# A change to a kernel

A Trainium2 kernel in raw Bass. Each change is traced through the code before it is run; then its result is given, and at the end why.

## The inputs

From the reference program:

~~~python
D_MODEL = 2048
BATCH = 1
SEQ = 256
DEPTH = 1
MEM_LEN = 256
MEM_HEADS = 4
MEM_HEAD_DIM = D_MODEL // MEM_HEADS
BLOCK_Q = 128
SB_HEADS = 8
SB_HEAD_DIM = D_MODEL // 16
SB_WIDTH = SB_HEADS * SB_HEAD_DIM
DIFF_HEADS = 8
DIFF_V_DIM = D_MODEL // 16
DIFF_QK_DIM = DIFF_V_DIM // 2
DIFF_Q_WIDTH = DIFF_HEADS * 2 * DIFF_QK_DIM
DIFF_WIDTH = DIFF_HEADS * DIFF_V_DIM
MIX_WIDTH = SB_WIDTH + DIFF_WIDTH
IN_SPLITS = (SB_WIDTH, SB_WIDTH, SB_WIDTH, DIFF_Q_WIDTH, DIFF_Q_WIDTH, DIFF_WIDTH)
IN_WIDTH = sum(IN_SPLITS)
ROPE_DIM = DIFF_QK_DIM // 4
ROPE_THETA = 500000.0
PEER_HEADS = 8
N_KEYS = 128
N_EXPERTS = N_KEYS * N_KEYS
PEER_TOPK = 16
PEER_QUERY_DIM = 256
PEER_HALF = PEER_QUERY_DIM // 2
PEER_TOKEN_BLOCK = 128
LN_EPS = 1e-5
RMS_EPS = 1e-6
DEEPNORM_ALPHA = (2 * DEPTH) ** 0.25
DEEPNORM_BETA = (8 * DEPTH) ** -0.25
kernel_name = "hybrid_stickbreak_diffattn_peer_deepnorm"
_drawn_inputs = setup_inputs
def setup_inputs(seed: int = 0) -> dict:
    key = jax.random.key(seed)
    ks = jax.random.split(key, 24)
    f32 = jnp.float32
    beta = DEEPNORM_BETA
    nrm = lambda k, shape: jax.random.normal(k, shape, dtype=f32)
    col_scale = jnp.concatenate([jnp.ones((2 * SB_WIDTH,), f32), beta * jnp.ones((SB_WIDTH,), f32),
                                 jnp.ones((2 * DIFF_Q_WIDTH,), f32), beta * jnp.ones((DIFF_WIDTH,), f32)])
    mkv_scale = jnp.concatenate([jnp.ones((D_MODEL,), f32), beta * jnp.ones((D_MODEL,), f32)])
    return {
        "x": nrm(ks[0], (BATCH, SEQ, D_MODEL)),
        "mem": nrm(ks[1], (BATCH, MEM_LEN, D_MODEL)),
        "w_in": nrm(ks[2], (DEPTH, D_MODEL, IN_WIDTH)) * (D_MODEL ** -0.5) * col_scale,
        "sb_norm_gain": 1.0 + 0.02 * nrm(ks[3], (DEPTH, SB_HEADS, SB_HEAD_DIM)),
        "df_lambda": 0.1 * nrm(ks[4], (DEPTH, 4, DIFF_QK_DIM)),
        "df_subln_gain": 1.0 + 0.02 * nrm(ks[5], (DEPTH, DIFF_V_DIM)),
        "w_o": nrm(ks[6], (DEPTH, MIX_WIDTH, D_MODEL)) * (MIX_WIDTH ** -0.5) * beta,
        "ln1_gain": 1.0 + 0.02 * nrm(ks[7], (DEPTH, D_MODEL)),
        "ln1_bias": 0.02 * nrm(ks[8], (DEPTH, D_MODEL)),
        "w_mq": nrm(ks[9], (DEPTH, D_MODEL, D_MODEL)) * (D_MODEL ** -0.5),
        "w_mkv": nrm(ks[10], (DEPTH, D_MODEL, 2 * D_MODEL)) * (D_MODEL ** -0.5) * mkv_scale,
        "w_mo": nrm(ks[11], (DEPTH, D_MODEL, D_MODEL)) * (D_MODEL ** -0.5) * beta,
        "ln2_gain": 1.0 + 0.02 * nrm(ks[12], (DEPTH, D_MODEL)),
        "ln2_bias": 0.02 * nrm(ks[13], (DEPTH, D_MODEL)),
        "w_pq": nrm(ks[14], (DEPTH, D_MODEL, PEER_HEADS * PEER_QUERY_DIM)) * (D_MODEL ** -0.5),
        "peer_sub_keys": nrm(ks[15], (DEPTH, 2, N_KEYS, PEER_HALF)) * (PEER_HALF ** -0.5),
        "peer_u": nrm(ks[16], (DEPTH, N_EXPERTS, D_MODEL)) * (D_MODEL ** -0.5),
        "peer_v": nrm(ks[17], (DEPTH, N_EXPERTS, D_MODEL)) * beta,
        "ln3_gain": 1.0 + 0.02 * nrm(ks[18], (DEPTH, D_MODEL)),
        "ln3_bias": 0.02 * nrm(ks[19], (DEPTH, D_MODEL)),
    }
def setup_inputs(seed=0):
    import zlib
    import numpy as np
    out = dict(_drawn_inputs(seed))
    spreads = {}
    factors = {'df_lambda': 3.234,
     'ln3_gain': 23.036,
     'ln3_bias': 23.541,
     'df_subln_gain': 2.676,
     'sb_norm_gain': 2.927}
    for name, (base, spread) in spreads.items():
        noise = np.random.default_rng([zlib.crc32(name.encode()), seed]).standard_normal(out[name].shape)
        drawn = base * np.exp(spread * noise) if base else spread * noise
        out[name] = __import__('jax').numpy.asarray(drawn.astype(out[name].dtype))
    for name, factor in factors.items():
        out[name] = (out[name] * factor).astype(out[name].dtype)
    return out
~~~

## The kernel

This version passes the check below. Parts that the changes do not touch are left out, as marked.

~~~python
import math
from collections import namedtuple
from contextlib import ExitStack
import concourse.bass as bass
from concourse import mybir
F32 = mybir.dt.float32
F32R = mybir.dt.float32r
U32 = mybir.dt.uint32
ALU = mybir.AluOpType
ACT = mybir.ActivationFunctionType
AX_X = mybir.AxisListType.X
P = 128
BANK = 512
# ... lines 14 to 19 left out
class Steps:
    def __init__(self, eng, sem):
        self.eng, self.sem, self.base, self.n = eng, sem, 0, 0
# ... lines 23 to 27 left out
    def enter(self, i, per):
        self.start, self.per = self.base + self.n, per
        self.base, self.n = self.start + i * per, 0
    def leave(self, times):
        assert self.n == self.per, (self.n, self.per)
        self.base, self.n = self.start + times * self.per, 0
def layer_program(nc, x, mem, w_in, sb_gain, df_lambda, df_gain, w_o, ln1_g, ln1_b, w_mq, w_mkv,
                  w_mo, ln2_g, ln2_b, w_pq, sub_keys, peer_u, peer_v, ln3_g, ln3_b, rope, out):
    D = x.shape[2]
    NT = x.shape[1] // P
    T = NT * P
    KB = D // P
    SK = 2
    NS = KB // SK
    NP = D // BANK
    SBH, DH = sb_gain.shape[1], sb_gain.shape[2]
# ... lines 44 to 47 left out
    NKEY = sub_keys.shape[2]
# ... lines 49 to 51 left out
    SB_SCALE, DF_SCALE, M_SCALE = DH ** -0.5, QD ** -0.5, (D // MH) ** -0.5
    assert (P, T, KB, NP) == (DH, 2 * P, 16, 4) and NKEY == P and PH == SBH == 8
    x_rows = x[0].rearrange("(t p) n -> p t n", p=P)
    mem_rows = mem[0].rearrange("(t p) n -> p t n", p=P)
# ... lines 56 to 61 stand in the diff
        def sb(name, cols, dt=F32):
            return ctx.enter_context(nc.sbuf_tensor(name, [P, cols], dt))
        def sem(name):
            return ctx.enter_context(nc.semaphore(name))
        RC = NT * D
        RAW, SPLIT = 8, 4
        SC = SK * BANK
        base = -(-nc.sbuf_base // 32) * 32
        TEMPS = 5632
        MASKS = 3 * P + T
        arena = sb("arena", 7 * RC + (RAW + 2 * SPLIT) * SC + TEMPS + MASKS + SBW)
# ... lines 73 to 80 stand in the diff
        ring = at("weight_ring", 0, RING)
        ta = at("temps", TA, TEMPS)
        ta_parts = at("temp_parts", TA, TEMPS, F32R)
        masks = at("masks", TA + TEMPS, MASKS)
        sbg = at("sb_gains", TA + TEMPS + MASKS, SBW)
        mask_parts = at("mask_parts", TA + TEMPS, MASKS, F32R)
        sbg_parts = at("sb_gain_parts", TA + TEMPS + MASKS, SBW, F32R)
        before, neg_after, neg_ones = [masks[:, n * P:(n + 1) * P] for n in range(3)]
# ... lines 89 to 92 left out
        def rows(r):
            return r[:, :].rearrange("p (t n) -> p t n", t=NT)
        def parts(hi, lo):
            return [[r[:, k * T:(k + 1) * T] for k in range(KB)] for r in (hi, lo)]
        def mixed_rest(k):
            kind, b, hh = k // SBH, k % SBH // 2, k % 2
# ... lines 99 to 110 left out
        x_in, mkT, x2 = rows(r5), blocks(r5), rows(r5)
        mem_in, mv, key_scores = rows(r6), rows(r6), rows(r6)
        def slots(r, n, first=0):
            return [r[:, (first + s) * SC:(first + s + 1) * SC] for s in range(n)]
        raw, w_hi, w_lo = slots(ring, RAW), slots(split_ring, SPLIT), slots(split_ring, SPLIT, SPLIT)
        UW = KB // 2 * P
        US = 3
# ... lines 118 to 132 stand in the diff
        v_hi, v_lo = [[parts_at] + [r5_parts[:, 2 * HALF + n * QTR:2 * HALF + (n + 1) * QTR]] +
                      [p3[:, (4 + 2 * s + n) * QTR:(5 + 2 * s + n) * QTR] for s in range(2)]
                      for n, parts_at in enumerate((mask_parts[:, 0:QTR], sbg_parts[:, SBW - QTR:SBW]))]
# ... lines 136 to 148 stand in the diff
        keysT = sb("keysT", 2 * NKEY)
        iota = sb("iota", TOPK)
        small = sb("small", 128)
# ... lines 152 to 157 stand in the diff
        k_st = ta[:, 0:512]
        df_st = ta[:, 512:1536].rearrange("p (t q c) -> p t q c", t=NT, q=2)
        ZC = 3 * P
        e_z = [ta[:, 1536 + n * ZC:1536 + (n + 1) * ZC] for n in range(2)]
        sp_z = [ta[:, 2304 + n * ZC:2304 + (n + 1) * ZC] for n in range(2)]
        sb_n = ta[:, 1536:2048].rearrange("p (b c) -> p b c", b=4)
# ... lines 164 to 195 left out
        ps = ctx.enter_context(nc.psum_tensor("ps", [P, 8, BANK], F32))
        def bank(b, n=1):
            return ps[:, b:b + n, :].rearrange("p b c -> p (b c)")
        x_landed = [sem(f"x_landed{q}") for q in range(NP)]
# ... lines 200 to 217 left out
        z_landed, gb_landed = sem("z_landed"), sem("gb_landed")
# ... lines 219 to 223 left out
        ks_ready, ks_copied = sem("ks_ready"), sem("ks_copied")
        spilled, x2_landed = sem("spilled"), sem("x2_landed")
        zeros_set, zeroed, g_added = sem("zeros_set"), sem("zeroed"), sem("g_added")
        sc_ready, top_ready, ntop_ready, gexp_ready = sem("sc_ready"), sem("top_ready"), sem("ntop_ready"), sem("gexp_ready")
        gsum_ready, gate_ready, idx_ready = sem("gsum_ready"), sem("gate_ready"), sem("idx_ready")
        u_landed = [sem(f"u_landed{s}") for s in range(US)]
        u_turned, u_hi_ready, u_lo_ready, u_used = sem("u_turned"), sem("u_hi_ready"), sem("u_lo_ready"), sem("u_used")
        gelu_ready = sem("gelu_ready")
        g_landed, e_scaled = [sem(f"g_landed{s}") for s in range(2)], sem("e_scaled")
# ... lines 233 to 238 stand in the diff
        IN_PAIRS = w_in.shape[2] // (2 * BANK)
        MKV0 = IN_PAIRS
        WO0 = MKV0 + w_mkv.shape[2] // (2 * BANK)
        MQ0 = WO0 + NP // 2
        MO0 = MQ0 + NP // 2
        PQ0 = MO0 + NP // 2
# ... lines 245 to 250 left out
        def _(sp):
            def load_x(qs):
                for q in qs:
                    cols = slice(q * BANK, (q + 1) * BANK)
                    sp.dma_start(x_in[:, :, cols], x_rows[:, :, cols]).then_inc(x_landed[q], 16)
            def load_pair(w, i, pair, first=False):
                for j in range(PS):
                    if not (first and j < RAW):
                        sp.wait_ge(lo_ready, pair * PS + (j + 1 - RAW))
                    cols = w[0][:, bass.ds(i * 2 * BANK + (j // NS) * BANK, BANK)]
                    src = cols.rearrange("(s k p) n -> s p k n", s=NS, p=P)[j % NS]
                    dst = raw[j % RAW].rearrange("p (k n) -> p k n", k=SK)
                    sp.dma_start(dst, src).then_inc(w_landed[j % RAW], 16)
# ... lines 264 to 267 left out
            sp.dma_start(mem_in, mem_rows).then_inc(mem_landed, 16)
# ... lines 269 to 273 left out
            def load_query_weights(pair, js):
                rows_of = w_pq[0].rearrange("(m q k s) n -> m q s k n", m=2, q=4, k=KB // 2)
                for j in js:
                    sp.wait_ge(lo_ready, (PQ0 + pair) * PS + (j + 1 - RAW))
                    m, k = j % NS // 4, SK * (j % 4)
                    cols = slice((2 * pair + j // NS) * BANK, (2 * pair + j // NS + 1) * BANK)
                    for q in range(4):
                        dst = raw[j % RAW][32 * q:32 * q + 32, :].rearrange("p (k n) -> p k n", k=SK)
                        sp.dma_start(dst, rows_of[m][q][:, k:k + SK, cols]).then_inc(w_landed[j % RAW], 16)
# ... lines 283 to 288 stand in the diff
                src = peer_u[0][bass.ds(i * P, P), h * (D // 2):(h + 1) * (D // 2)]
                src = src.rearrange("(c r) (q x) -> q r c x", c=4, q=4)
# ... lines 291 to 297 stand in the diff
            for u in range(US, 8):
                sp.wait_ge(u_turned, u - US + 1)
                load_u(u // 2, u % 2, u % US)
            with sp.Fori(0, (UNITS - 8) // 6 - 0) as n:
                for k in range(6):
                    u = 8 + k
                    sp.wait_ge(u_turned, n * 6 + (u - US + 1))
                    load_u(n * 3 + u // 2, u % 2, u % US)
            for u in range(8 + (UNITS - 8) // 6 * 6, UNITS):
# ... lines 307 to 313 stand in the diff
                        sp.wait_ge(u_turned, UNITS - n)
                    elif first:
                        sp.wait_ge(u_used, UNITS)
                    else:
                        sp.wait_ge(v_lo_ready, i * 4 + (2 * n + 2 - 8))
                    sp.dma_start(v_raw[2 * b + n], peer_v[0][bass.ds(i * NKEY, NKEY), n * HALF:(n + 1) * HALF])\
                        .then_inc(v_landed[2 * b + n], 16)
            sp.wait_ge(g_added, NT * PH * TOPK * 16)
# ... lines 322 to 325 left out
            with sp.Fori(1, NKEY // 2) as i:
                for b in range(2):
                    sp.wait_ge(e_scaled, i * 2 + (b - 1))
                    load_gates(i * 2 + b, b)
                    load_v(i * 2 + b, b)
            for n in range(2 * NT):
                t, cols = n // 2, slice(n % 2 * D // 2, (n % 2 + 1) * D // 2)
                sp.wait_ge(y_ready, n + 1)
                sp.dma_start(out_rows[:, t, cols], y_out[:, t, cols]).then_inc(y_stored, 16)
            sp.wait_ge(y_stored, 16 * 2 * NT)
        @block.tensor
        def _(pe):
# ... lines 338 to 345 left out
            def slices(kind, js, pair, acts, par, spare):
                b0 = 2 * par
                for j in js:
# ... lines 349 to 352 left out
                    for k in range(SK):
                        kk = j % NS * SK + k
                        a_hi, a_lo = acts[0][kk], acts[1][kk]
                        first, last = kk == 0, kk == KB - 1
# ... lines 357 to 362 left out
                        else:
                            for nb in range(4):
                                for n, (a, w) in enumerate(((a_hi, hi), (a_lo, hi), (a_hi, lo))):
                                    m = nc.tensor.matmul(ps[:, b0 + nb // 2, (nb % 2) * T:(nb % 2 + 1) * T],
# ... lines 367 to 369 left out
                                                         skip_group_check=True)
# ... lines 371 to 397 left out
            def attention_body(b, kind):
# ... lines 399 to 427 left out
                for hh in range(2):
                    pe.wait_ge(sp_ready, b * 2 + hh + 1)
                    nc.tensor.matmul(ps[:, 2 + hh, 0:ZC], neg_after[:, :], sp_z[hh], start=True, stop=False,
                                     skip_group_check=True)
                    nc.tensor.matmul(ps[:, 2 + hh, P:T], neg_ones[:, :], sp_z[hh][:, T:ZC], start=False, stop=True,
                                     skip_group_check=True).then_inc(stick_ready, 1)
# ... lines 434 to 522 left out
            def key_products(pair, s):
# ... lines 524 to 529 left out
                m.then_inc(ks_ready, 1)
# ... lines 531 to 534 left out
                slices("cols", range(10, 16), pair, x2T, 1, 1)
                key_products(pair, 1)
            def native_unit(i, h, slot, b):
# ... lines 538 to 567 stand in the diff
                    m = nc.tensor.matmul(ps[:, 4 * t + q, :], e[:, c], v, start=first and n == 0, stop=False,
                                         skip_group_check=True)
                return m
            def last_block(i, b):
                pe.wait_ge(e_lo_ready, i + 1)
# ... lines 573 to 576 left out
                        m = products(t, q, b)
                    m.then_inc(v_used, 2)
            def mix_block(i, b, first=False):
# ... lines 580 to 585 stand in the diff
                    for t in range(NT):
                        m = products(t, q, b, first)
                    m.then_inc(v_used, 1)
            pe.wait_ge(gelu_ready, NKEY - 1 + HELD)
            for b in range(2):
                mix_block(b, b, first=b == 0)
            with pe.Fori(1, NKEY // 2 - 1) as i:
# ... lines 593 to 598 stand in the diff
            steps = Steps(act, act_step)
            act.dma_start(rope_cs[:, :].rearrange("p (t c) -> p t c", t=NT),
                          rope.rearrange("(t p) c -> p t c", p=P)).then_inc(small_landed, 16)
            act.dma_start(lam_in, df_lambda[0].rearrange("a d -> (a d)").partition_broadcast(P)).then_inc(small_landed, 16)
            act.dma_start(sbg[:, :], sb_gain[0].rearrange("h d -> (h d)").partition_broadcast(P)).then_inc(small_landed, 16)
            act.dma_start(dfg[:, :], df_gain[0].partition_broadcast(P)).then_inc(small_landed, 16)
            act.sem_inc(proj_taken, CREDIT)
            act.sem_inc(ks_copied, CREDIT)
            act.sem_inc(oT_copied, CREDIT)
            act.sem_inc(gelu_ready, HELD)
            act.sem_inc(pT_copied, CREDIT)
            def copy_turned(dst, nth, groups):
                for g in groups:
                    act.wait_ge(turned, nth + g + 1)
                    nc.scalar.activation(dst[:, g * 2 * T:(g + 1) * 2 * T], ps[:, 4 + (nth + g) % 4, :],
                                         ACT.Copy).then_inc(turned_hi, 1)
# ... lines 615 to 623 left out
            def split_hi(pair, js, start=False):
                for j in js:
# ... lines 626 to 632 left out
                    nc.scalar.activation(w_hi[j % SPLIT], raw[j % RAW], ACT.Copy).then_inc(hi_ready, 1)
            def take(kind, dst, col, pair, s, b0):
                act.wait_ge(w_used, pair * PS + (s + 1) * NS)
                if kind == "rows":
                    nc.scalar.activation(dst[:, :, bass.ds(col, BANK)], ps[:, b0:b0 + 2, :],
                                         ACT.Copy).then_inc(proj_taken, 1)
                else:
                    nc.scalar.activation(dst[:, bass.ds(col, 2 * BANK)], bank(b0, 2), ACT.Copy).then_inc(proj_taken, 1)
# ... lines 641 to 659 left out
            def attention_body(b, kind):
# ... lines 661 to 685 left out
                dst, width = (r5, 2 * BANK) if kind == "cols" else (mv, BANK)
# ... lines 687 to 740 left out
            nc.scalar.activation(keysT[:, :], ps[:, 7, 0:2 * NKEY], ACT.Copy).then_inc(keysT_copied, 1)
            copy_turned_whole(p1, 24, [xw[:, g * 2 * T:(g + 1) * 2 * T] for g in range(8)])
            def copy_scores(n, tk, panels=NP):
                act.wait_ge(ks_copied, panels + CREDIT)
                nc.scalar.activation(tk.sc, r6[:, bass.ds(n * 2 * NKEY, 2 * NKEY)], ACT.Copy).then_inc(sc_ready, 1)
            def gate_exps(n, tk):
                act.wait_ge(top_ready, n + 1)
                nc.scalar.activation(tk.ntop, tk.top[:, 0:1], ACT.Copy, scale=-1.0).then_inc(ntop_ready, 1)
                act.wait_ge(ntop_ready, n + 1)
                nc.scalar.activation(tk.top, tk.top, ACT.Exp, bias=tk.ntop, accum_out=tk.gsum).then_inc(gexp_ready, 1)
            def gate_shares(n, tk):
                act.wait_ge(gexp_ready, n + 1)
                act.wait_ge(gsum_ready, n + 1)
                nc.scalar.activation(gate_all[:, bass.ds(n * TOPK, TOPK)], tk.top, ACT.Copy, scale=tk.gsum).then_inc(gate_ready, 1)
            for i in range(NP // 2):
                def take_scores(s):
                    act.wait_ge(ks_ready, i * 2 + s + 1)
                    nc.scalar.activation(key_scores[:, :, bass.ds((i * 2 + s) * BANK, BANK)],
                                         ps[:, 4 + 2 * s:6 + 2 * s, :], ACT.Copy).then_inc(ks_copied, 1)
                def take_queries(s):
# ... lines 761 to 763 left out
                    nc.scalar.activation(pq_st[s].rearrange("p b t -> p (b t)"), bank(2 * s, 2),
                                         ACT.Copy).then_inc(proj_taken, 1)
# ... lines 766 to 780 left out
                else:
# ... lines 782 to 786 left out
                    split_hi(PQ0 + i, range(12, 16))
                    gate_shares(1, tk_first)
                    take_queries(1)
# ... lines 790 to 816 stand in the diff
                gate_shares(n, tk)
            act.preload_act_table_set("gelu_and_others")
            with act.Fori(0, SPREAD - MOVED) as m:
                spread_search(m, tk_first)
            with act.Fori(SPREAD - MOVED, SPREAD) as m:
                spread_search(m, tk_last)
            act.preload_act_table_set("gelu_and_others")
            done = NATIVE + SPREAD * PER
            with act.Fori(0, (UNITS - 4 - done) // 6) as n:
                for b in range(3):
                    for h in range(2):
                        unit_hi(n * 6 + (done + 3 + 2 * b + h), (2 * b + h) % US)
                    take_hidden(n * 3 + (done // 2 + b), b)
            unit_hi(UNITS - 1, (UNITS - 1) % US)
            take_hidden(NKEY - 2, (NKEY - 2) % 3)
            def expert_parts(i, b, first=False):
# ... lines 833 to 839 stand in the diff
                if not first:
                    act.wait_ge(v_used, i * 4 + (q - 3))
                nc.scalar.activation(v_hi[q], v_raw[2 * b + q // 2][:, q % 2 * QTR:(q % 2 + 1) * QTR],
                                     ACT.Copy).then_inc(v_hi_ready, 1)
            def v_parts(pair, b, last=False):
                i = pair * 2 + b
                for q in range(4):
                    v_part(i, pair, b, q)
                    if q == 1 and not last:
                        expert_parts(i + 1, 1 - b)
            act.wait_ge(u_turned, UNITS)
            v_part(0, 0, 0, 0, first=True)
            act.wait_ge(u_used, UNITS - 1)
            expert_parts(0, 0, True)
            v_part(0, 0, 0, 1, first=True)
            take_hidden(NKEY - 1, (NKEY - 1) % 3)
            expert_parts(1, 1, True)
# ... lines 857 to 863 stand in the diff
            v_parts(NKEY // 2 - 1, 1, last=True)
        @block.gpsimd
        def _(pool):
            steps = Steps(pool, pool_step)
            pool.sem_inc(o_normed, CREDIT)
            for dst, v in ((ident, 0.0), (before, 1.0), (neg_after, -1.0), (neg_ones, -1.0), (causal, 0.0)):
# ... lines 870 to 885 left out
            pool.sem_inc(consts_ready, 1)
# ... lines 887 to 894 left out
            def power(src, dst, nth):
                pool.wait_ge(ms_ready, nth)
                nc.gpsimd.tensor_tensor(dst, src, nhalf, ALU.pow).then_inc(rms_ready, 1)
# ... lines 898 to 902 left out
            def stage(b):
                nc.gpsimd.tensor_copy(k_st, r1[:, bass.ds(b * 2 * T + SBH * T, 2 * T)]).then_inc(k_staged, 1)
                src = df_qk.rearrange("p t (q c) -> p t q c", q=2)[:, :, :, bass.ds(b * 2 * P, 2 * P)]
# ... lines 906 to 920 left out
            for n, (g, b) in enumerate(((ln1_g, ln1_b), (ln2_g, ln2_b))):
                if n:
                    pool.wait_ge(x_ready, 4 * n)
                pool.dma_start(gain_b, g[0].partition_broadcast(P)).then_inc(gb_landed, 16)
                if n == 0:
                    pool.dma_start(bias_b, b[0].partition_broadcast(P)).then_inc(gb_landed, 16)
                else:
                    for c in range(8):
                        src = b[0].rearrange("(c k s) -> c k s", c=8, s=32)[c]
                        pool.dma_start(by_mixed(bias_b)[:, c // 4, :, c % 4], src.partition_broadcast(P)).then_inc(gb_landed, 16)
                pool.wait_ge(var_ready, n + 1)
                nc.gpsimd.tensor_tensor(rstd, veps, nhalf[:, 0:NT], ALU.pow).then_inc(rstd_ready, 1)
                for g in range(8):
# ... lines 934 to 936 left out
                    src = xw[:, g * 2 * T:(g + 1) * 2 * T] if n else whole[g % 4]
                    nc.gpsimd.tensor_tensor(lo, src, hi.bitcast(F32), ALU.subtract).then_inc(turned_lo_ready, 1)
                if n == 0:
                    pool.wait_ge(cT_ready, MH)
                    pool.dma_start(keys_in.rearrange("p (s d) -> p s d", s=2),
# ... lines 942 to 947 stand in the diff
                if n:
                    pool.wait_ge(g_added, n * TOPK * 16)
                carry_wait()
# ... lines 951 to 963 stand in the diff
                nc.gpsimd.tensor_tensor(rstd[:, t:t + 1], veps[:, t:t + 1], nhalf[:, 0:1], ALU.pow).then_inc(rstd_ready, 1)
        @block.vector
        def _(dve):
# ... lines 967 to 970 left out
            def turned_lo(dst, nth, groups):
                for g in groups:
                    hi, lo = [r[:, g * 2 * T:(g + 1) * 2 * T] for r in dst]
                    dve.wait_ge(turned_hi, nth + g + 1)
                    nc.vector.tensor_tensor(lo, ps[:, 4 + (nth + g) % 4, :], hi.bitcast(F32),
                                            ALU.subtract).then_inc(turned_taken, 1)
            def split_lo(pair, js):
                for j in js:
                    dve.wait_ge(hi_ready, pair * PS + j + 1)
                    nc.vector.tensor_tensor(w_lo[j % SPLIT], raw[j % RAW], w_hi[j % SPLIT].bitcast(F32),
                                            ALU.subtract).then_inc(lo_ready, 1)
# ... lines 982 to 991 left out
            dve.sem_inc(roped, 1)
# ... lines 993 to 1106 left out
            def norm(z, dst, nth):
# ... lines 1108 to 1112 left out
                dve.wait_ge(gb_landed, (32, 32 + 16 + 128)[nth])
                for q in range(NP):
# ... lines 1115 to 1126 left out
                    for t in range(NT):
                        steps.wait(but=NT - 1 - t)
                        now, bias = dst[:, t, cols], bias_b[:, cols]
                        if nth:
                            now, bias = [by_mixed(a)[:, q // 2, :, 2 * (q % 2):2 * (q % 2) + 2] for a in (dst[:, t], bias_b)]
# ... lines 1132 to 1139 left out
            for h in range(MH):
# ... lines 1141 to 1143 left out
                nc.vector.tensor_scalar(nmx[:, 2 * h:2 * h + 2], mx[:, 2 * h:2 * h + 2], -M_SCALE, None,
                                        ALU.mult).then_inc(cmax_ready, 1)
# ... lines 1146 to 1152 left out
            for g in range(KB // 2):
                hi, lo = [r[:, g * 2 * T:(g + 1) * 2 * T] for r in (p1, p3)]
                dve.wait_ge(co_hi, g + 1)
                nc.vector.tensor_tensor(lo, ps[:, 4 + g % 4, :], hi.bitcast(F32), ALU.subtract).then_inc(co_copied, 1)
            residual(x1, x1, MO0)
            norm(x1, x2, 1)
            def turn_unit(u, slot, nth, held=True):
                dve.wait_ge(u_landed[slot], nth * 64)
                if held:
# ... lines 1162 to 1169 stand in the diff
                both = [slice(s * NKEY, (s + 1) * NKEY) for s in range(2)]
                first = [slice(16 * s, 16 * s + 8) for s in range(2)]
                second = [slice(16 * s + 8, 16 * s + 16) for s in range(2)]
# ... lines 1173 to 1222 left out
                nc.vector.tensor_scalar(idx_all[:, bass.ds(n * TOPK, TOPK)], tk.idxf, float(T), token[:, bass.ds(n, 1)],
                                        ALU.mult, ALU.add).then_inc(idx_ready, 1)
            GROUPS = 13
# ... lines 1226 to 1231 left out
                dve.wait_ge(sc_ready, n + 1)
                search(n, tk_first, rest_between)
                split_lo(PQ0, [20 + 8 * n])
# ... lines 1235 to 1287 stand in the diff
                    nc.vector.tensor_tensor(v_lo[q], v_raw[2 * b + q // 2][:, q % 2 * QTR:(q % 2 + 1) * QTR],
                                            v_hi[q].bitcast(F32), ALU.subtract).then_inc(v_lo_ready, 1)
                    if q == 0 and not last:
                        scale(i + 1, 1 - b)
# ... lines 1292 to 1302 stand in the diff
                    dve.wait_ge(x2_landed, 256)
                chunk = [slice(q * BANK, (q + 1) * BANK) for q in range(NP)]
                for q in range(NP + 1):
                    if q < NP:
                        steps.did(nc.vector.scalar_tensor_tensor(out=y_out[:, t, chunk[q]], in0=x2_back[:, t, chunk[q]], scalar=ALPHA,
                                                                 in1=ps[:, 4 * t + q, :], op0=ALU.mult, op1=ALU.add))
                    if q > 0:
                        steps.wait(but=int(q < NP))
# ... lines 1311 to 1313 left out
                nc.vector.tensor_scalar(veps[:, t:t + 1], mvar[:, t, 1:2], LN_EPS, None, ALU.add).then_inc(var_ready, 1)
                dve.wait_ge(gb_landed, 208)
# ... lines 1316 to 1320 left out
                for n, c in enumerate(halves_of):
                    steps.wait(but=1 - n)
                    nc.vector.scalar_tensor_tensor(out=y_out[:, t, c], in0=y_out[:, t, c], scalar=rstd[:, t:t + 1],
                                                   in1=bias3_b[:, c], op0=ALU.mult, op1=ALU.add).then_inc(y_ready, 1)
# ... lines 1325 to 1347 left out
~~~

## The check

Each version is built for the chip and then run in the instruction-level simulator with its race detector on. The run must end, and the outputs must be finite and agree with the reference within bounds. A version can fail by a data race, a semaphore race, a deadlock, NaN or inf, wrong values, a read of memory that it has not written, or a refusal by the build. The simulator fills memory that was never written with NaN and refuses most reads of bytes that still belong to an earlier tile.

## Change 1, to the kernel above

~~~diff
--- before.py
+++ after.py
@@ -56,6 +56,7 @@
     out_rows = out[0].rearrange("(t p) n -> p t n", p=P)
     gates_dram = nc.dram_tensor("gates_scratch", (P * P * T,), F32, kind="Internal").ap()
     x2_dram = nc.dram_tensor("x2_scratch", (P, NT * D), F32, kind="Internal").ap()
+    picked_dram = nc.dram_tensor("x2_picked_scratch", (32, D), F32, kind="Internal").ap()
     gates_by_one = gates_dram.rearrange("(e one) -> e one", one=1)
     gates_by_expert = gates_dram.rearrange("(e t) -> e t", t=T)
     with ExitStack() as ctx:
@@ -73,8 +74,7 @@
         def at(name, col, cols, dt=F32):
             return nc.alloc_sbuf_tensor_at(name, [P, cols], dt, offset=base + 4 * col)
         RING = (RAW + 2 * SPLIT) * SC
-        HOME = {0: RING, 2: RING + RC, 4: RING + 2 * RC, 6: RING + 3 * RC, 1: RING + 4 * RC, 3: RING + 5 * RC,
-                5: RING + 6 * RC}
+        HOME = {n: RING + s * RC for s, n in enumerate((2, 4, 6, 0, 1, 3, 5))}
         TA = RING + 7 * RC
         r0, r1, r2, r3, r4, r5, r6 = [at(f"region{n}", HOME[n], RC) for n in range(7)]
         p0, p1, p3, p4 = [at(f"parts{n}", HOME[n], RC, F32R) for n in (0, 1, 3, 4)]
@@ -118,15 +118,27 @@
         UNITS = 2 * NKEY
         SEARCHES = NT * PH
         EARLY, DENSE = 2, 2
-        SPREAD, MOVED = SEARCHES - EARLY - DENSE, 2
+        SPREAD, MOVED = SEARCHES - EARLY - DENSE, 3
         NATIVE = 6 * DENSE
         PER = 18
+        PLAIN = (3, 7)
+        PICKED = 32
+        ET = T - PICKED
+        LINES = 2 * P * PICKED // P
+        dot_after = {6 + 2 * c: c for c in range(LINES // 2)}
+        ACTED = 72
+        add_after = {ACTED + 2 + c * 8 // 5: c for c in range(LINES // 2)}
+        def split_rank(y):
+            body, y = y // PER, y % PER
+            return body * (PER - 2 * len(PLAIN)) + y - 2 * sum(2 * b + 1 < y for b in PLAIN)
+        def is_split(y):
+            return y % PER // 2 not in PLAIN
         u_raw = [at(f"u_raw{s}", HOME[5] + s * UW, UW) for s in range(US)]
         u_t = [at(f"u_turned{s}", HOME[5] + (US + s) * UW, UW) for s in range(US)]
         u_lo = [at(f"u_lo{s}", HOME[5] + (US + s) * UW, UW, F32R) for s in range(US)]
         u_hi = [at(f"u_hi{s}", HOME[5] + (2 * US + s) * UW, UW, F32R) for s in range(US)]
         xw = r0
-        E = at("experts", 0, NKEY * T)
+        E = at("experts", 0, NKEY * ET)
         HALF, QTR = D // 2, D // 4
         r5_parts = at("parts5", HOME[5], RC, F32R)
         v_raw = [r5[:, s * HALF:(s + 1) * HALF] for s in range(2)] + [r3[:, s * HALF:(s + 1) * HALF] for s in range(2)]
@@ -136,13 +148,15 @@
         e_hi, e_lo = [[ta_parts[:, 4096 + (2 * n + s) * T:4096 + (2 * n + s + 1) * T] for s in range(2)]
                       for n in range(2)]
         g_ring = [ta[:, 5120 + s * T:5120 + (s + 1) * T] for s in range(2)]
-        gain3_b, bias3_b = ta[:, 0:D], ta[:, D:2 * D]
-        x2_back = rows(r1)
+        x2_back, y_out = rows(at("x2_back", 0, RC)), rows(at("y_out", RC, RC))
+        ends = at("last_gain_bias", 2 * RC, 2 * D)
+        gain3_b, bias3_b = ends[:, 0:D], ends[:, D:2 * D]
+        lines = [r0[:, s * D:(s + 1) * D] for s in range(2)] + [ta[:, s * D:(s + 1) * D] for s in range(2)]
+        x2_four, line_sum = r1[:, 0:D], r1[:, D:2 * D]
         def by_mixed(a):
             return a.rearrange("p (h k q s) -> p h k q s", h=2, q=4, s=32)
         def mixed_parts(q):
             return [(slice((2 * q + n) * T, (2 * q + n + 1) * T), 2 * (q % 2) + n) for n in range(2)]
-        y_out = rows(r0)
         ident = sb("ident", P)
         rope_cs = sb("rope_cs", NT * 2 * ROT)
         dfg = sb("dfg", DH)
@@ -152,6 +166,9 @@
         token = sb("token", NT * PH)
         idx_all = sbg[:, 0:NT * P].bitcast(U32)
         gate_all = sbg[:, NT * P:2 * NT * P]
+        fold, pick_of = keysT[:, 0:P], keysT[:, P:2 * P].bitcast(U32)
+        line_of, line_gate = rope_cs[:, 0:PICKED].bitcast(U32), rope_cs[:, PICKED:2 * PICKED]
+        line_dot, line_act = dfg[:, 0:PICKED], dfg[:, PICKED:2 * PICKED]
         cos2 = rope_cs[:, :].rearrange("p (t c) -> p t c", t=NT)[:, :, 0:ROT]
         sin2 = rope_cs[:, :].rearrange("p (t c) -> p t c", t=NT)[:, :, ROT:2 * ROT]
         HR = ROT // 2
@@ -233,6 +250,10 @@
         v_landed = [sem(f"v_landed{s}") for s in range(4)]
         e_hi_ready, e_lo_ready, v_hi_ready, v_lo_ready = sem("e_hi_ready"), sem("e_lo_ready"), sem("v_hi_ready"), sem("v_lo_ready")
         v_used = sem("v_used")
+        pick_ready, pick_landed, x2_four_landed = sem("pick_ready"), sem("pick_landed"), sem("x2_four_landed")
+        fold_set, pad_set = sem("fold_set"), sem("pad_set")
+        line_landed = [sem(f"line_landed{s}") for s in range(4)]
+        line_used, line_acted, line_weighed = sem("line_used"), sem("line_acted"), sem("line_weighed")
         waited, waited_dve = sem("waited"), sem("waited_dve")
         y_ready, y_stored = sem("y_ready"), sem("y_stored")
         PS = 2 * NS
@@ -283,6 +304,9 @@
             load_query_weights(0, range(12))
             sp.wait_ge(x_ready, 2 * NP)
             sp.dma_start(x2_dram, r5[:, :]).then_inc(spilled, 16)
+            for c in range(8):
+                dst = picked_dram.rearrange("t (c k s) -> t c k s", c=8, s=32)[:, c]
+                sp.dma_start(dst, by_mixed(x2[P - PICKED:P, 1, :])[:, c // 4, :, c % 4]).then_inc(spilled, 16)
             load_query_weights(0, range(12, PS))
             load_query_weights(1, range(PS))
             def load_u(i, h, slot):
@@ -291,7 +315,7 @@
                 for q in range(4):
                     dst = u_raw[slot][32 * q:32 * q + 32, :].rearrange("p (c x) -> p c x", c=4)
                     sp.dma_start(dst, src[q]).then_inc(u_landed[slot], 16)
-            sp.wait_ge(spilled, 16)
+            sp.wait_ge(spilled, 16 * 9)
             sp.wait_ge(turned, 32)
             for u in range(US):
                 load_u(u // 2, u % 2, u)
@@ -307,7 +331,7 @@
                 sp.wait_ge(u_turned, u - US + 1)
                 load_u(u // 2, u % 2, u % US)
             def load_gates(i, b):
-                sp.dma_start(g_ring[b], gates_by_expert[bass.ds(i * P, P), :]).then_inc(g_landed[b], 16)
+                sp.dma_start(g_ring[b][:, 0:ET], gates_by_expert[bass.ds(i * P, P), 0:ET]).then_inc(g_landed[b], 16)
             def load_v(i, b, first=False):
                 for n in range(2):
                     if first and b == 0:
@@ -538,30 +562,42 @@
                 pe.wait_ge(u_turned, i * 2 + (h + 1))
                 for k in range(KB // 2):
                     kk = h * (KB // 2) + k
-                    m = nc.tensor.matmul(ps[:, b, 0:T], u_t[slot][:, k * P:(k + 1) * P], xw[:, kk * T:(kk + 1) * T],
+                    m = nc.tensor.matmul(ps[:, b, 0:ET], u_t[slot][:, k * P:(k + 1) * P], xw[:, kk * T:kk * T + ET],
                                          start=kk == 0, stop=kk == KB - 1)
                 m.then_inc(u_used, 1)
-            def split_unit(i, h, slot, b):
-                pe.wait_ge(u_lo_ready, i * 2 + (h + 1 - NATIVE))
+            def split_unit(rank, h, slot, b):
+                pe.wait_ge(u_lo_ready, rank + (h + 1))
                 for k in range(KB // 2):
                     kk = h * (KB // 2) + k
                     c = slice(k * P, (k + 1) * P)
                     for n, (u, x) in enumerate(((u_hi[slot], x2T[0]), (u_hi[slot], x2T[1]), (u_lo[slot], x2T[0]))):
-                        m = nc.tensor.matmul(ps[:, b, 0:T], u[:, c], x[kk], start=kk == 0 and n == 0,
+                        m = nc.tensor.matmul(ps[:, b, 0:ET], u[:, c], x[kk][:, 0:ET], start=kk == 0 and n == 0,
                                              stop=kk == KB - 1 and n == 2)
                 m.then_inc(u_used, 1)
-            def expert_block(unit_kind, i, b):
+            def plain_block(i, b):
                 pe.wait_ge(gelu_ready, i + 1)
                 for h in range(2):
-                    unit_kind(i, h, (2 * b + h) % US, b)
-            with pe.Fori(0, DENSE) as n:
+                    native_unit(i, h, (2 * b + h) % US, b)
+            def split_block(i, b, rank):
+                pe.wait_ge(gelu_ready, i + 1)
+                for h in range(2):
+                    split_unit(rank, h, (2 * b + h) % US, b)
+            with pe.Fori(0, DENSE) as m:
                 for b in range(3):
-                    expert_block(native_unit, n * 3 + b, b)
-            with pe.Fori(0, NKEY // 3 - DENSE) as n:
+                    plain_block(m * 3 + b, b)
+            with pe.Fori(0, SPREAD) as m:
+                for b in range(PER // 2):
+                    i = m * (PER // 2) + (NATIVE // 2 + b)
+                    if b in PLAIN:
+                        plain_block(i, b % 3)
+                    else:
+                        split_block(i, b % 3, m * split_rank(PER) + split_rank(2 * b))
+            done = NATIVE // 2 + SPREAD * PER // 2
+            with pe.Fori(0, (NKEY - done) // 3) as m:
                 for b in range(3):
-                    expert_block(split_unit, n * 3 + (NATIVE // 2 + b), b)
-            for i in range(NKEY - NKEY % 3, NKEY):
-                expert_block(split_unit, i, i % 3)
+                    split_block(m * 3 + (done + b), b, m * 6 + (split_rank(SPREAD * PER) + 2 * b))
+            for i in range(NKEY - (NKEY - done) % 3, NKEY):
+                split_block(i, i % 3, split_rank(SPREAD * PER) + 2 * (i - done))
             def products(t, q, b, first=False):
                 c = slice(t * P, (t + 1) * P)
                 for n, (e, v) in enumerate(((e_hi[b], v_hi[q]), (e_hi[b], v_lo[q]), (e_lo[b], v_hi[q]))):
@@ -580,6 +616,8 @@
                 for q in range(4):
                     if q == 0:
                         pe.wait_ge(e_lo_ready, i + 1)
+                    if first and q == 0:
+                        pe.wait_ge(pad_set, 1)
                     if first and q == 1:
                         pe.wait_ge(gelu_ready, NKEY + HELD)
                     pe.wait_ge(v_lo_ready, i * 4 + (q + 1))
@@ -593,6 +631,11 @@
                 for b in range(2):
                     mix_block(i * 2 + b, b)
             mix_block(NKEY - 2, 0)
+            pe.wait_ge(fold_set, 6)
+            pe.wait_ge(line_used, LINES)
+            for q in range(4):
+                nc.tensor.matmul(ps[:, 4 + q, :], fold, line_sum[:, q * BANK:(q + 1) * BANK], start=False, stop=False,
+                                 skip_group_check=True)
             last_block(NKEY - 1, 1)
         @block.scalar
         def _(act):
@@ -790,27 +833,33 @@
                     take_scores(1)
             def take_hidden(i, b):
                 act.wait_ge(u_used, i * 2 + 2)
-                nc.scalar.activation(E[:, bass.ds(i * T, T)], ps[:, b, 0:T], ACT.Gelu).then_inc(gelu_ready, 1)
+                nc.scalar.activation(E[:, bass.ds(i * ET, ET)], ps[:, b, 0:ET], ACT.Gelu).then_inc(gelu_ready, 1)
             def unit_hi(u, slot):
                 act.wait_ge(u_turned, u + 1)
                 nc.scalar.activation(u_hi[slot][:, :], u_t[slot][:, :], ACT.Copy).then_inc(u_hi_ready, 1)
             act.preload_act_table_set("gelu_and_others")
-            with act.Fori(0, DENSE) as m:
+            for m in range(DENSE):
                 n = m + EARLY
+                last = m == DENSE - 1
                 copy_scores(n, tk_first)
                 for b in range(3):
                     take_hidden(m * 3 + b, b)
                     if b == 1:
                         gate_exps(n, tk_first)
+                        if last:
+                            for u in range(NATIVE, NATIVE + 2):
+                                unit_hi(u, u % US)
+                if last:
+                    unit_hi(NATIVE + 2, (NATIVE + 2) % US)
                 gate_shares(n, tk_first)
-            for u in range(NATIVE, NATIVE + 3):
-                unit_hi(u, u % US)
             def spread_search(m, tk):
                 n = m + (EARLY + DENSE)
                 copy_scores(n, tk)
                 for b in range(PER // 2):
                     for h in range(2):
-                        unit_hi(m * PER + (NATIVE + 3 + 2 * b + h), (2 * b + h) % US)
+                        y = 3 + 2 * b + h
+                        if is_split(y):
+                            unit_hi(m * PER + (NATIVE + y), (2 * b + h) % US)
                     take_hidden(m * (PER // 2) + (NATIVE // 2 + b), b % 3)
                     if b == 5:
                         gate_exps(n, tk)
@@ -833,7 +882,7 @@
                 act.wait_ge(e_scaled, i + 1)
                 if not first:
                     act.wait_ge(v_used, i * 4 - 4)
-                nc.scalar.activation(e_hi[b], E[:, bass.ds(i * T, T)], ACT.Copy).then_inc(e_hi_ready, 1)
+                nc.scalar.activation(e_hi[b][:, 0:ET], E[:, bass.ds(i * ET, ET)], ACT.Copy).then_inc(e_hi_ready, 1)
             def v_part(i, pair, b, q, first=False):
                 if q % 2 == 0:
                     act.wait_ge(v_landed[2 * b + q // 2], pair * 16 + 16)
@@ -857,7 +906,12 @@
             for q in range(2, 4):
                 v_part(0, 0, 0, q, first=True)
             v_parts(0, 1)
-            with act.Fori(1, NKEY // 2 - 1) as pair:
+            with act.Fori(1, ACTED // 2) as pair:
+                for b in range(2):
+                    v_parts(pair, b)
+            act.wait_ge(line_used, LINES // 2)
+            nc.scalar.activation(line_act, line_dot, ACT.Gelu).then_inc(line_acted, 1)
+            with act.Fori(ACTED // 2, NKEY // 2 - 1) as pair:
                 for b in range(2):
                     v_parts(pair, b)
             v_parts(NKEY // 2 - 1, 0)
@@ -942,6 +996,13 @@
                                    sub_keys[0].rearrange("s n d -> n s d")).then_inc(keys_landed, 16)
             def carry_wait():
                 pool.sem_inc(waited, 1)
+            pool.wait_ge(ks_ready, NP)
+            pool.memset(fold, 0.0).then_inc(fold_set, 1)
+            pool.wait_ge(fold_set, 1)
+            for j in range(4):
+                d = slice(32 * j, 32 * j + 32)
+                nc.gpsimd.tensor_copy(fold[d, P - 32:P], ident[d, d]).then_inc(fold_set, 1)
+            pool.sem_inc(fold_set, 1)
             for n in range(NT * PH):
                 pool.wait_ge(idx_ready, n + 1)
                 pool.wait_ge(gate_ready, n + 1)
@@ -951,13 +1012,34 @@
                 for j in range(n * TOPK, (n + 1) * TOPK):
                     pool.indirect_dma_start(gates_by_one, bass.IndirectOffsetOnAxis(ap=idx_all[:, j:j + 1], axis=0),
                                             gate_all[:, j:j + 1], None, compute_op=ALU.add).then_inc(g_added, 16)
+            pool.wait_ge(pick_ready, 1)
+            for j in range(4):
+                to, of = slice(32 * j, 32 * j + 32), slice(P - PICKED, P)
+                pool.dma_start(line_of[to], pick_of[of, 32 * j:32 * j + 32]).then_inc(pick_landed, 16)
+                pool.dma_start(line_gate[to], gate_all[of, P + 32 * j:P + 32 * j + 32]).then_inc(pick_landed, 16)
+            pool.wait_ge(u_used, UNITS - 1)
+            for e in e_hi + e_lo:
+                m = pool.memset(e[:, ET:T], 0.0)
+            m.then_inc(pad_set, 1)
             pool.wait_ge(u_used, UNITS)
-            pool.dma_start(gain3_b, ln3_g[0].partition_broadcast(P)).then_inc(gb_landed, 16)
-            pool.dma_start(bias3_b, ln3_b[0].partition_broadcast(P)).then_inc(gb_landed, 16)
-            for t in range(NT):
-                for c in range(8):
-                    src = by_mixed(x2_dram[:, t * D:(t + 1) * D])[:, c // 4, :, c % 4]
-                    dst = x2_back[:, t, c * T:(c + 1) * T].rearrange("p (k s) -> p k s", s=32)
+            for j in range(4):
+                pool.dma_start(x2_four[32 * j:32 * j + 32, :], picked_dram).then_inc(x2_four_landed, 16)
+            pool.wait_ge(pick_landed, 128)
+            for c in range(LINES):
+                if c >= 4:
+                    pool.wait_ge(line_used, c - 3)
+                carry_wait()
+                k = c % PICKED
+                pool.indirect_dma_start(lines[c % 4], None, (peer_u if c < PICKED else peer_v)[0],
+                                        bass.IndirectOffsetOnAxis(ap=line_of[:, k:k + 1], axis=0)).then_inc(line_landed[c % 4], 16)
+                if c == LINES // 2 + 12:
+                    pool.wait_ge(e_lo_ready, 64)
+                    pool.dma_start(gain3_b, ln3_g[0].partition_broadcast(P)).then_inc(gb_landed, 16)
+                    pool.dma_start(bias3_b, ln3_b[0].partition_broadcast(P)).then_inc(gb_landed, 16)
+                if LINES // 2 + 12 <= c < LINES // 2 + 28:
+                    t, q = divmod(c - LINES // 2 - 12, 8)
+                    src = by_mixed(x2_dram[:, t * D:(t + 1) * D])[:, q // 4, :, q % 4]
+                    dst = x2_back[:, t, q * T:(q + 1) * T].rearrange("p (k s) -> p k s", s=32)
                     pool.dma_start(dst, src).then_inc(x2_landed, 16)
             for t in range(NT):
                 pool.wait_ge(var_ready, 3 + t)
@@ -1162,8 +1244,8 @@
                     dve.wait_ge(u_used, u - (US - 1))
                 nc.vector.transpose(u_t[slot][:, :].rearrange("p (k c r) -> p c k r", k=KB // 2, c=4),
                                     u_raw[slot][:, :].rearrange("p (c k s) -> p c k s", c=4, k=KB // 2)).then_inc(u_turned, 1)
-            def unit_lo(u, slot):
-                dve.wait_ge(u_hi_ready, u - (NATIVE - 1))
+            def unit_lo(rank, slot):
+                dve.wait_ge(u_hi_ready, rank + 1)
                 nc.vector.tensor_tensor(u_lo[slot][:, :], u_t[slot][:, :], u_hi[slot][:, :].bitcast(F32),
                                         ALU.subtract).then_inc(u_lo_ready, 1)
             def search(n, tk, gap):
@@ -1235,53 +1317,55 @@
             split_lo(PQ0, range(13 + 8 * EARLY, 2 * PS))
             for u in range(US):
                 turn_unit(u, u, 1, held=False)
-            with dve.Fori(0, DENSE) as m:
-                steps.enter(m, GROUPS)
+            turned_at = (2, 4, 6, 9, 11, 13)
+            for m in range(DENSE):
                 def turn_between(k):
                     steps.wait()
-                    if k in (2, 4, 6, 9, 11, 13):
-                        j = (2, 4, 6, 9, 11, 13).index(k)
-                        turn_unit(m * 6 + (US + j), j % US, m * 2 + (2 + j // US))
-                    else:
-                        dve.sem_inc(waited_dve, 1)
+                    if k in turned_at:
+                        u = m * 6 + US + turned_at.index(k)
+                        turn_unit(u, u % US, u // US + 1)
+                    elif m == DENSE - 1 and k in (12, 14):
+                        u = NATIVE + (k - 12) // 2
+                        unit_lo(u - NATIVE, u % US)
                 dve.wait_ge(sc_ready, m + (EARLY + 1))
-                dve.sem_inc(waited_dve, 1)
                 search(m + EARLY, tk_first, turn_between)
-            steps.leave(DENSE)
             def turn_and_lo(k, m, order=lambda: None):
                 u = NATIVE + US + k
                 turn_unit(m * PER + u, u % US, m * (PER // US) + (u // US + 1))
                 order()
-                unit_lo(m * PER + (u - 1), (u - 1) % US)
+                if is_split(k + 2):
+                    unit_lo(m * split_rank(PER) + split_rank(k + 2), (u - 1) % US)
             def spread_search(m, tk):
                 for k in range(PER - 15):
                     turn_and_lo(k, m)
                 turn_and_lo(PER - 15, m, lambda: dve.wait_ge(sc_ready, m + (EARLY + DENSE + 1)))
                 search(m + (EARLY + DENSE), tk, lambda k: turn_and_lo(PER - 15 + k, m, steps.wait))
-            for u in range(NATIVE, NATIVE + 2):
-                unit_lo(u, u % US)
             for first, end, tk in ((0, SPREAD - MOVED, tk_first), (SPREAD - MOVED, SPREAD, tk_last)):
                 with dve.Fori(first, end) as m:
                     steps.enter(m - first if first else m, GROUPS)
                     spread_search(m, tk)
                 steps.leave(end - first)
+            dve.wait_ge(idx_ready, SEARCHES)
+            nc.vector.tensor_scalar(pick_of[P - PICKED:P, :], idx_all[P - PICKED:P, P:2 * P], 8, None,
+                                    ALU.logical_shift_right).then_inc(pick_ready, 1)
             done = NATIVE + SPREAD * PER
+            ranked = split_rank(SPREAD * PER)
             with dve.Fori(0, (UNITS - 4 - done) // 6) as n:
                 for k in range(6):
                     u = done + US + k
                     turn_unit(n * 6 + u, u % US, n * 2 + (u // US + 1))
-                    unit_lo(n * 6 + (u - 1), (u - 1) % US)
+                    unit_lo(n * 6 + (ranked + US + k - 1), (u - 1) % US)
             u = UNITS - 1
             turn_unit(u, u % US, u // US + 1)
-            unit_lo(u - 1, (u - 1) % US)
-            unit_lo(u, u % US)
+            unit_lo(ranked + u - 1 - done, (u - 1) % US)
+            unit_lo(ranked + u - done, u % US)
             def scale(i, b):
                 dve.wait_ge(g_landed[b], i // 2 * 16 + 16 if isinstance(i, int) else i * 8 + (16 - 8 * b))
-                now = E[:, bass.ds(i * T, T)]
-                nc.vector.tensor_tensor(now, now, g_ring[b], ALU.mult).then_inc(e_scaled, 1)
+                now = E[:, bass.ds(i * ET, ET)]
+                nc.vector.tensor_tensor(now, now, g_ring[b][:, 0:ET], ALU.mult).then_inc(e_scaled, 1)
             def rests(i, b, last=False):
                 dve.wait_ge(e_hi_ready, i + 1)
-                nc.vector.tensor_tensor(e_lo[b], E[:, bass.ds(i * T, T)], e_hi[b].bitcast(F32), ALU.subtract)\
+                nc.vector.tensor_tensor(e_lo[b][:, 0:ET], E[:, bass.ds(i * ET, ET)], e_hi[b][:, 0:ET].bitcast(F32), ALU.subtract)\
                     .then_inc(e_lo_ready, 1)
                 for q in range(4):
                     dve.wait_ge(v_hi_ready, i * 4 + (q + 1))
@@ -1292,11 +1376,34 @@
             dve.wait_ge(gelu_ready, 1 + HELD)
             scale(0, 0)
             dve.wait_ge(gelu_ready, NKEY - 1 + HELD)
-            with dve.Fori(0, NKEY // 2 - 1) as i:
-                for b in range(2):
-                    rests(i * 2 + b, b)
-            rests(NKEY - 2, 0)
-            rests(NKEY - 1, 1, last=True)
+            def line_here(c):
+                dve.wait_ge(line_landed[c % 4], c // 4 * 16 + 16)
+            def dot_line(c):
+                if c == 0:
+                    dve.wait_ge(x2_four_landed, 64)
+                line_here(c)
+                nc.vector.tensor_tensor_reduce(lines[c % 4], lines[c % 4], x2_four, 1.0, 0.0, ALU.mult, ALU.add,
+                                               line_dot[:, c:c + 1]).then_inc(line_used, 1)
+            def add_line(c):
+                line_here(LINES // 2 + c)
+                if c == 0:
+                    dve.wait_ge(line_weighed, 1)
+                    m = nc.vector.tensor_scalar(line_sum, lines[c % 4], line_dot[:, c:c + 1], None, ALU.mult)
+                else:
+                    dve.wait_ge(line_used, LINES // 2 + c)
+                    m = nc.vector.scalar_tensor_tensor(out=line_sum, in0=lines[c % 4], scalar=line_dot[:, c:c + 1],
+                                                       in1=line_sum, op0=ALU.mult, op1=ALU.add)
+                m.then_inc(line_used, 1)
+            for i in range(NKEY):
+                rests(i, i % 2, last=i == NKEY - 1)
+                if i in dot_after:
+                    dot_line(dot_after[i])
+                if i == ACTED + 1:
+                    dve.wait_ge(line_acted, 1)
+                    dve.wait_ge(pick_landed, 128)
+                    nc.vector.tensor_tensor(line_dot, line_act, line_gate, ALU.mult).then_inc(line_weighed, 1)
+                if i in add_after:
+                    add_line(add_after[i])
             for t in range(NT):
                 dve.wait_ge(v_used, NKEY * 4 - 2 + 2 * t)
                 if t == 0:
~~~

### Trace

1. The diff, in order.
   - `picked_dram` is a new (32, D) DRAM scratch.
   - `HOME` is reordered to 2,4,6,0,1,3,5.
   - `MOVED` goes from 2 to 3. New are `PLAIN`, `PICKED`=32, `ET`=224, `LINES`=64, `split_rank` and `is_split`. E shrinks to 128·224 columns.
   - `x2_back`, `y_out` and gain/bias move to columns 0, 4096 and 8192. `lines` take r0 and ta[0:4096]; `x2_four` and `line_sum` take r1.
   - `fold`/`pick_of` alias keysT, `line_of`/`line_gate` alias rope_cs, `line_dot`/`line_act` alias dfg. Twelve semaphores are added.
   - SP adds eight spills, waits 144 and loads gates `0:ET`.
   - PE gets plain and split blocks, a pad wait and four fold matmuls into banks 4-7.
   - ACT unrolls dense, moves the first `unit_hi` calls, skips plain units and adds a Gelu on `line_dot`.
   - Pool builds fold, moves picks, zeroes pads, gathers 64 lines and reloads x2 and gains.
   - DVE unrolls dense, ranks `unit_lo`, shifts indices, and adds dots and sums between `rests`.

2. Layout. RING = 16·1024 = 16384 and RC = 4096. E ends at 128·224 = 28672 = RING+3·RC, exactly where r0 starts, so `xw` survives all Gelu writes. r1 is at 32768, r3 at 36864, r5 at 40960, TA at 45056. r5 still touches TA, as the nine 1024-column unit buffers need: u_t ends at ta 2048 and u_hi covers ta[2048:5120].

3. Does E reach live scores in r6 (24576 on)? Spread body 11 copies scores n=15 (r6[3840:4096]) and then writes blocks 105 to 113, ending at 25536, which is r6[0:960]. Scores n<4 are long consumed. The placements of `tk_first` and `tk_last` are left out. With MOVED=3, `tk_first` ends after block 86, column 19488, below r4 at 20480; the old limit was 96·256=24576, exactly old r4. Where `tk_last` lies cannot be checked here.

4. Ranks. `split_rank(2b)` for b=0,1,2,4,5,6,8 gives 0,2,4,6,8,10,12, and `split_rank(18)`=14. Over 12 bodies that is 168, plus 28 tail units = 196; plain units are 12+48 = 60; the sum is 256. PE tail: done=114, (128−114)//3=4 trips cover 114..125, then 126 and 127 with ranks 192 and 194. Bank and slot follow i%3, since 114 is a multiple of 3.

5. ACT order. Units 12, 13, 14 come in dense. The spread bodies give y=3..20 without 6,7,14,15; body 11 ends at unit 230. Four trips of six give 231..254, then 255. DVE gives y=k+2 for k=0..17 with the same skips, after units 12 and 13 at gaps 12 and 14 of the second dense search. The counters match: unit y=16 of body 0 has rank 12 on both sides.

6. Can the moved `unit_hi` deadlock? ACT runs `gate_exps(3)`, which waits `top_ready`, before `unit_hi(12)`; DVE waits that copy at gap 12. In the passing spread loop DVE's unit y=15 is needed at gap 10, and ACT makes it only after `gate_exps`, so `top_ready` comes before gap 10. Unit 12 is turned at gap 9, 13 at 11, 14 at 13. `turn_unit(14)` waits u_used 12: block 5 needs gelu_ready 6, which is HELD plus early blocks. `unit_hi(14)` follows `take_hidden(5)`, which also needs only u_used 12. No cycle.

7. Slot reuse with plain units. `turn_unit(u)` waits u_used u−2, so unit u−3 is finished. A plain unit's u_t is neither halved by ACT nor overwritten by `unit_lo`, since both test `is_split`. When a split unit follows, its u_hi overwrite comes after u_turned u+1, hence after that same wait.

8. The removed `waited_dve` increments: each only followed a wait. `steps.wait()` remains and waits stay in program order. `steps.enter` starts from base+n, so the unrolled count carries on.

9. Spills. One full spill plus eight makes 9·16 = 144, and SP waits that before u_raw overwrites r5. The mapping `[:, c//4, :, c%4]` to natural chunk c is the one the x2 reload uses. `picked_dram` thus holds tokens 224..255 in natural order, matching raw peer_u rows.

10. Fold and picks. Pool waits ks_ready 4, so all key products are done with keysT. `fold_set` gets 1+4+1 = 6; the bare increment may fire early, but 6 needs every copy. The wait of 1 can be met only by the memset. Copies read `ident[d, d]` on their own partitions. Scores at n·256 in r6 with t stride 2048 imply n=t·8+h, so idx columns 128..255 are t=1. idx = e·256+token, and shifting by 8 gives e; the Trainium skill's vector-state page states logical shifts are exact on raw 32-bit lanes. Eight DMAs give pick_landed 128.

11. Pads. Pool memsets ta[4096:5120] column tails after u_used 255. This is u_hi slot 2, last held by unit 254; unit 255 uses slot 0. ACT and DVE then touch only `0:ET`. Only the last memset increments `pad_set`; the queue is strict FIFO per Q7 core, and completion joins all eight cores, so each core's earlier shares come first. PE waits `pad_set` before the first product.

12. Lines. First gathers follow u_used 256, so xw, u_t and u_hi are free; lines stop at ta 4096, below e_hi. Gather c waits line_used c−3, which means line c−4 is consumed. Each slot has one semaphore and one DMA in flight: line 32 waits 8·16+16 = 144. Dots fall at i=6..68 and adds at i=74..123, with distinct keys. `add_line` waits line_used 32+c for its own previous sum.

13. Cycle through ACT? ACT waits line_used 32 after pair 35; DVE reaches it after i=68, whose inputs are already made. DVE waits `line_acted` after `rests(73)`, whose halves ACT makes after the Gelu. Pool at c=44 waits line_used 41 and e_lo_ready 64, both reached before DVE needs line 44. PE waits line_used 64, given after i=123, before block 127. No cycle.

14. Do the reloads at columns 0..12288 hit live E? That is blocks 0..54; e_lo_ready 64 closes it, and ACT's reads of those blocks precede via e_hi_ready. x2_landed gets 16·16 = 256, gb_landed 176+32 = 208, as waited.

15. Values. PE products give zero for tokens 224..255. The fold matmuls add row 32j+p of `line_sum` to partition 96+p in banks 4-7, `start=False`, after block 0 set the bits. Line k of group j is pair 32j+k, with dot, Gelu and gate in the same column. All 128 pairs are covered. Fold and sum are both F32, N=512, one bank.

16. Operand rules. Two-input vector instructions start at partition 0 on both inputs; the shift stays in 96:128. Widths: rope_cs 64 holds 32+32, and dfg 128 holds 64. The form of `tensor_tensor_reduce` and the F32R memset cannot be checked from the printed code.

17. No fault is found. The riskiest new access is the x2 and gain reload into E, closed by `pool.wait_ge(e_lo_ready, 64)`; next come the pads, closed by `pe.wait_ge(pad_set, 1)`. Remaining doubt is the unseen `tk_last` placement and builder acceptance. The forecast is that the version passes.

Verdict before the run: it passes the check (chance of passing: 77 in 100).

### Result

The version was refused by the build.

~~~text
AssertionError: memset: ap has dtype dt.float32r, which MEMSET cannot write (the compiler back end fails NEFF generation with NCC_IXCG864, an ISA check); memset a float32 bitcast of the access pattern instead, ap.bitcast(dt.float32), which fills it with the constant's float32 bits (a float32r matmul truncates the low 12 mantissa bits of whatever the tile holds)
  line 1453, in kernel: layer_program(nc, *args, out)
  line 919, in layer_program: @block.gpsimd
  line 1022, in _: m = pool.memset(e[:, ET:T], 0.0)
~~~

## Trying a fix

The message says that `memset` was given an access pattern of dtype float32r, which MEMSET cannot write, at `m = pool.memset(e[:, ET:T], 0.0)`. The loop runs over `e_hi + e_lo`, and these are slices of `ta_parts`, which is declared with `F32R` over the bytes of `ta`. Change 1 added the loop to zero columns 224 to 255 of the four tiles, because all other writers now stop at `ET`. Step 16 left this form open. The repair has to write the same 32 columns under a dtype that MEMSET takes, and still before `pad_set` rises. A float32 bitcast of each slice does so: zero has the same bits in both types, and the low bits a float32r matmul truncates are already zero. The other new memset, on `fold`, goes through the plain F32 `keysT` and needs nothing.

~~~diff
--- before.py
+++ after.py
@@ -1020,5 +1020,5 @@
             pool.wait_ge(u_used, UNITS - 1)
             for e in e_hi + e_lo:
-                m = pool.memset(e[:, ET:T], 0.0)
+                m = pool.memset(e[:, ET:T].bitcast(F32), 0.0)
             m.then_inc(pad_set, 1)
             pool.wait_ge(u_used, UNITS)
~~~

The bitcast changes only the dtype: the same columns get zero, `u_used` and `pad_set` order them as before, and `e_hi` is already read through such a bitcast in `rests`. No space or count moves. The build stopped in the Pool block, so the vector code after it has not been built yet: `tensor_tensor_reduce` and the shift into `pick_of` could still be refused. The unseen place of `tk_last` stays a smaller doubt. A pass is more likely than not. Chance of passing: 70 in 100.

The patched version failed with a data race.

~~~text
RaceCondition: Serialization hazard (Pool instruction with Q7 core 0 reading SBUF partitions 32-47 then Pool instruction with Q7 core 2 reading SBUF partitions 32-47): the earlier instruction is Pool instruction #88 and engine Pool is only synchronized with Pool instructions through #86 when the current instruction issues; two Q7 cores both reading, or both writing, the same 16 SBUF partitions at the same time can corrupt data and hang the Pool engine (seen on trn2 hardware). Make the Pool engine wait for the earlier instruction's completion before it issues the current one.
Earlier instruction:
I-9183 :  PL TensorCopy out=[dt.float32@keysT_set+8288:[[256, 32], [1, 32]]] in=[dt.float32@ident_set+4128:[[128, 32], [1, 32]]]  update:S[fold_set]++1
Current instruction:
[cut]
~~~

### A second try, on top of the first

The float32r refusal is gone; a race that it hid now shows. The earlier instruction is a Pool copy into `keysT`, offset 8288 = 32·256 + 96, from `ident`, 4128 = 32·128 + 32: the `fold` copy of `j` = 1. Cores are counted from the operand's start partition, so there core 0 reads partitions 32-47. In a Pool instruction that starts at partition 0, core 2 reads them. That instruction is cut; likely it is a later full-height Pool read. The message puts the copy at #88 and Pool's knowledge at #86, likely the memset, behind `pool.wait_ge(fold_set, 1)`. After the four copies change 1 only has a bare `pool.sem_inc(fold_set, 1)`. Pool has to wait for their completions. The memset gives 1 and the copies 4, so 5 covers them all, ahead of every later Pool instruction. The copies share no partitions with each other, and the pad memsets start at partition 0.

~~~diff
--- before.py
+++ after.py
@@ -1003,4 +1003,5 @@
                 d = slice(32 * j, 32 * j + 32)
                 nc.gpsimd.tensor_copy(fold[d, P - 32:P], ident[d, d]).then_inc(fold_set, 1)
+            pool.wait_ge(fold_set, 5)
             pool.sem_inc(fold_set, 1)
             for n in range(NT * PH):
~~~

Only the memset and the four copies can bring `fold_set` to 5, so every later Pool instruction follows the copies, whichever one was cut. The bare increment now comes after that wait and takes the count to 6, which the tensor engine still waits for. The copies depend on nothing later, so no cycle arises. The whole kernel is evidently built now. What remains is that this race may have hidden a later one, around the gathered lines, `tk_last` or the final values. Chance of passing: 69 in 100.

The patched version passed the check.

The run confirms the two patches together. The wait for 5 was not run without the bitcast, and the patched version was not run on a chip. Each cures its own fault: the pads are still written, and Pool waits for its copies. Given up is the overlap of the `fold` copies with the Pool work behind them. The bare increment to 6 adds nothing to the order of the copies, since 5 already covers them; to drop it, `pe.wait_ge(fold_set, 6)` would have to wait for 5. The cut instruction was never identified, so the second try's reading of it remains a guess.

## Why change 1 failed

By the builder's own message, MEMSET takes no float32r access pattern, whatever the constant. Before the change nothing printed memset `e_hi` or `e_lo`: the scalar and vector engines wrote all `T` columns, so no pad existed.

The second fault's rule is in the race message. Two different Q7 cores must not read, or write, the same 16 partitions at once, so Pool must wait for the earlier instruction to complete before it issues the later one. The Trainium skill's GPSIMD Engine Reference says that consecutive Pool instructions are no barrier between cores. The copies with `j` above 0 start off partition 0, which shifts their cores, and `pool.sem_inc(fold_set, 1)` waits for none of them.

On a chip. The build refuses this version, so no program exists and nothing reaches a chip.

The trace in hindsight. Step 16 stopped short: it saw the F32R memset, said that its form could not be checked, and step 17 still forecast a pass. That the tiles are float32r was fully printed; whether the builder takes them was the open part. The code hinted at the danger: the subtraction in `rests` reads `e_hi` through `.bitcast(F32)`, and this is the only printed memset of a float32r tile.

Step 11 followed the same four memsets for timing and ordering and never asked about the operand's dtype. Step 10 let the bare `pool.sem_inc(fold_set, 1)` pass because six needs every copy. That count is right for the tensor engine's wait, but nothing made Pool itself wait, and the run after the first try showed a race on the copy with `j` = 1. Step 10 did not ask which cores serve `fold[d, P - 32:P]`. The patched version waits for 5.

To carry over. When a change adds a memset, look up the dtype under which its tile was declared; MEMSET cannot write a float32r access pattern, even for zero, and a float32 bitcast of it, as the message puts it, cures that.
